# A change to a kernel

A Trainium2 kernel in raw Bass. Each change is traced through the code before it is run; then its result is given, and at the end why.

## The inputs

From the reference program:

~~~python
D_MODEL = 1024
BATCH = 1
SEQ = 512
DEPTH = 2
MIX_WIDTH = D_MODEL
ATTN_WIDTH = MIX_WIDTH // 2
POOL_WIDTH = MIX_WIDTH - ATTN_WIDTH
HEAD_DIM = 64
N_HEADS = ATTN_WIDTH // HEAD_DIM
N_KV_HEADS = 2
GROUP = N_HEADS // N_KV_HEADS
KV_WIDTH = N_KV_HEADS * HEAD_DIM
WINDOW = 128
BLOCK = 128
ROT_DIM = HEAD_DIM // 4
ROPE_THETA = 500000.0
POOL_WINDOWS = (2, 4, 8, 16)
N_POOL_GROUPS = len(POOL_WINDOWS)
POOL_GROUP_WIDTH = POOL_WIDTH // N_POOL_GROUPS
IN_WIDTH = ATTN_WIDTH + 2 * KV_WIDTH + POOL_WIDTH
D_FF = ((int(np.ceil(8 * D_MODEL / 3)) + 255) // 256) * 256
N_MOD = 6
EPS = 1e-6
NEG_INF = -1e30
DEPTH_2 = 1
HG_HEADS = 8
HG_DK = 128
HG_DV = D_MODEL // HG_HEADS
HG_DIM_K = HG_HEADS * HG_DK
HG_DIM_V = HG_HEADS * HG_DV
RET_HEADS = 4
RET_DK = 256
RET_DV = 256
RET_DIM_K = RET_HEADS * RET_DK
RET_DIM_V = RET_HEADS * RET_DV
ROPE_BASE = 10000.0
MAX_POS_OFFSET = 4096
CHUNK = 64
N_GROUPS = 4
EXPERTS_PER_GROUP = 8
N_EXPERTS = N_GROUPS * EXPERTS_PER_GROUP
def setup_inputs(seed=0):
    out = dict(first_inputs(seed))
    for name, value in second_inputs(seed + 1).items():
        if name != "x":
            out[name + "_2"] = value
    return out
def setup_inputs(seed=0):
    import zlib
    import numpy as np
    out = dict(_drawn_inputs(seed))
    spreads = {}
    factors = {'sinks': 2.987, 'b_group_2': 4.411, 'b_router_2': 2.768}
    for name, (base, spread) in spreads.items():
        noise = np.random.default_rng([zlib.crc32(name.encode()), seed]).standard_normal(out[name].shape)
        drawn = base * np.exp(spread * noise) if base else spread * noise
        out[name] = __import__('jax').numpy.asarray(drawn.astype(out[name].dtype))
    for name, factor in factors.items():
        out[name] = (out[name] * factor).astype(out[name].dtype)
    return out
~~~

## The kernel

This version passes the check below. Parts that the changes do not touch are left out, as marked.

~~~python
from contextlib import ExitStack
import concourse.bass as bass
import concourse.mybir as mybir
import numpy as np
from concourse.alu_op_type import AluOpType as ALU
F32 = mybir.dt.float32
I32 = mybir.dt.int32
F32R = mybir.dt.float32r
ACT = mybir.ActivationFunctionType
AXX = mybir.AxisListType.X
P = 128
D = 1024
KD = D // P
S = 512
# ... lines 15 to 79 left out
LINE = 32
# ... lines 81 to 141 left out
    dist = np.abs(np.arange(S + 3 * P)[None, :] - 3 * P - np.arange(P)[:, None])
    strip = gamma[:, None, None] ** dist[None] * np.where(dist == 0, 2.0, 1.0) * RDK ** -0.5
    c["iota"] = np.tile(np.arange(P, dtype=np.float32), (P, 1))
    p, n = np.arange(P)[:, None], np.arange(2 * T)[None, :]
    c["entries"] = np.concatenate([4 * S - 2 * (P * n + p), 4 * S + (p >= CAP)], 1).astype(np.float32)
    c["before"] = (np.arange(P)[:, None] < np.arange(P)[None, :]).astype(np.float32)
    c["decay"] = strip.astype(np.float32)
    return c
def laid_out(inputs):
    columns = lambda a: a.reshape(LAYERS, KD, P).transpose(2, 0, 1)
    rows = lambda *parts: np.repeat(np.concatenate(parts, 1).reshape(LAYERS, 4, 512), 32, 1)
    b = np.asarray(inputs["ada_b"])
    g = {n: np.asarray(inputs[n]) for n in ("g_pre_mix", "g_pre_ffn", "g_post_mix", "g_post_ffn")}
    vec = [np.stack([columns(b[:, c:c + D]), columns(b[:, c + D:c + 2 * D]), columns(g[n])], 2)
           for c, n in ((0, "g_pre_mix"), (3 * D, "g_pre_ffn"))]
    gate = np.stack([rows(b[:, 2 * D:3 * D], b[:, 5 * D:]), rows(g["g_post_mix"], g["g_post_ffn"])], 2)
    return {"mod_vec": np.ascontiguousarray(np.stack(vec, 2).reshape(P, -1)),
            "gate_vec": np.ascontiguousarray(gate.reshape(LAYERS, P, -1))}
def build(nc, A, K, out, stop=None):
    with ExitStack() as ctx:
        sems = {}
        def sem(name):
            if name not in sems:
                sems[name] = ctx.enter_context(nc.semaphore(name))
            return sems[name]
        arena_size = 53184
        arena_at = (nc.sbuf_base + 4 * LINE - 1) // (4 * LINE) * (4 * LINE)
        arena = ctx.enter_context(nc.sbuf_tensor("arena", [P, arena_size], F32))
        top = [0]
        def view(memory, at, shape):
            names = "abcd"[:len(shape)]
            return memory[:, at:at + int(np.prod(shape))].rearrange(
                f"p ({' '.join(names)}) -> p {' '.join(names)}", **dict(zip(names[1:], shape[1:])))
        split_parts = {}
        def view_r(at, shape):
            n = int(np.prod(shape))
            if (at, n) not in split_parts:
                split_parts[at, n] = nc.alloc_sbuf_tensor_at(f"split_{at}_{n}", [P, n], F32R, offset=arena_at + 4 * at)
            return view(split_parts[at, n], 0, shape)
        def take(*shape):
            at = top[0]
            top[0] += int(np.prod(shape))
            assert top[0] <= arena_size, top[0]
            return view(arena, at, shape)
        def align():
            top[0] = (top[0] + LINE - 1) // LINE * LINE
            return top[0]
        def take_split(*shape):
            at = align()
            take(2, *shape)
            return view_r(at, (2, *shape))
        psum = ctx.enter_context(nc.psum_tensor("psum", [P, 8, 512], F32))
        def bank(b):
            return psum[:, b, :]
        ring = [take(SLOT) for _ in range(RING)]
        x_at = top[0]
        x = take(T, D)
        hT_at = align()
        hT = take(KD, S)
        mixT = hT
        ident = take(P)
        eps = take(1)
        half = take(1)
        lnv, rstd = take(T), take(T)
        mx = take(2, HEADS)
        small_top = align()
        gate_m, gate_f = take(D), take(D)
        crep = take(KD, 32)
        mod_row = take(3, 512)
        gate_row = take(512)
        one_row = take(4, P)
        mod_vec = take(LAYERS, 2, 3, KD)
        mod_col = take(LAYERS, 2, 2, KD)
        cos1, sin1 = take(T, ROT_HALF), take(T, ROT_HALF)
        rt = [take(T, ROT_HALF) for _ in range(3)]
        ang_tmp = take(T, ROT_HALF)
        inv1 = take(ROT_HALF)
        pos_i, pos_f = take(T), take(T)
        sink, pscale = take(LAYERS, HEADS), take(LAYERS, POOL_G)
        ccol, csil = take(KD), take(KD)
# ... lines 222 to 228 stand in the diff
        full_row = view(arena, norm_at + 3 * D, (KD, P))
        sig = view(arena, norm_at, (2, 2, 512))
        region = top[0]
        mixer = take(2 * P + POOL_G * 3 * P)
        window = mixer[:, 0:2 * P]
        poolm = mixer[:, 2 * P:].rearrange("p (a b c) -> p a b c", a=POOL_G, b=3)
        b_in = take(IN_W)
        gate_vec = take(2, 512)
        assert top[0] <= region + KD * S
        top[0] = region + KD * S
        proj = take(T, IN_W)
        qkT = take(6, S)
        kdup = take(T, 2, 2, HD)
        probsT = take(HEADS, 2, P)
        pooled = take(2, S)
        mixer_top = top[0]
        hT_lo = [view_r(region + h * 4 * S, (4, S)) for h in range(2)]
        top[0] = region + KD * S
        actT_at = align()
        actT = take(KF, S)
        mlp_pieces = [view_r(at, (2, PIECE)) for at in (norm_at + 2 * D, align(), actT_at, actT_at + 2 * PIECE, actT_at + 4 * PIECE)]
        pieces_at = top[0]
        take(2, PIECE)
        mix_lo = [view_r(actT_at + 12 * S + h * 4 * S, (4, S)) for h in range(2)]
        IN_HI_AT = (actT_at + 20 * S, top[0], pieces_at, pieces_at + 2 * max(IN_WIDTHS))
        take(2 * max(IN_WIDTHS))
        rawT = view(arena, region + KD * S, (KD, S))
        part_tmp = view(arena, norm_at, (4, S))
        def in_piece(l, c, q):
            w, n = IN_WIDTHS[c], UNIT_AT["in", l, c] % RING
            at = n * SLOT + 2 * w * q
            return view(arena, at, (2, w)), view_r(IN_HI_AT[q], (2, w)), view_r(at, (2, w))
        rope_flat = probs.rearrange("p a b c -> p (a b c)")
        def rope_tile(a, i):
            n = 10 * ROT_HALF
            return rope_flat[:, (T * a + i) * n:(T * a + i + 1) * n].rearrange("p (h d) -> p h d", h=10)
        hT_hi = [view_r(hT_at + h * 4 * S, (4, S)) for h in range(2)]
        act_pieces = [view_r(hT_at + 2 * S * b, (2, S)) for b in range(4)]
        def mlp_at(p):
            return (p + 1) % 2 if p < MLP_PIECES - 4 else (2, 3, 4, 1)[p - MLP_PIECES + 4]
        def act_at(p):
            return (p + 1) % 2 if p < MLP_PIECES - 4 else (2, 3, 1, 0)[p - MLP_PIECES + 4]
        def hT_part(a, k):
            return (hT_hi, hT_lo)[a][k // 4][:, k % 4]
        def mix_part(a, k):
            return (hT_hi, mix_lo)[a][k // 4][:, k % 4]
        top[0] = small_top
        o_hg_at = top[0]
        o_hgT = take(HG, S)
        masks_at = top[0]
        masks = take(LEVELS, P)
        restart = take(S)
        ones = take(P)
        inv2 = take(1)
        hg_g, ret_g = take(HG), take(2 * RH)
        rope2_at = top[0]
        cos2, sin2 = take(S), take(S)
        heads_top = align()
        lb, one_lb, minus_lb = take(HG), take(HG), take(HG)
        align()
        sigs = take(4, S)
        q_h = take(S)
        k_h = take(2, S)
        lf = take(2, S)
        cum_f, cum_b, cumx_b = take(S), take(S), take(S)
        gate_h = take(2, S)
        vT, v_h = take(S), take(T, P)
        lev_e = take(2, 2, S)
        lev_qk = take(2, 2, S)
        xf_q, xf_k, xb_q, xb_k = (take(4, P) for _ in range(4))
        et_b = take(T)
        scoresT = take(T, S)
        osq, rs_h = take(S), take(S)
        diag = bass.AP(scoresT.tensor, scoresT.offset, [[arena_size, P], [S + P, T], [1, P]])
        hg_top = top[0]
        top[0] = heads_top
        o_retT = take(2 * RH, S)
        rq, rk = take(2, S), take(2, S)
        rv = take(T, RDK)
        rgate = take(2, 2, S)
# ... lines 309 to 315 left out
        ret_top = top[0]
        top[0] = heads_top + 8 * S
        merged_at = top[0]
        mergedT = take(KD, S)
        gsig_at = top[0]
# ... lines 321 to 323 left out
        ln1_at = align()
# ... lines 325 to 332 left out
        before = take(P)
# ... lines 334 to 367 left out
        align()
        w2_high_at = top[0]
        take(SLOT)
        assert top[0] <= arena_size, top[0]
# ... lines 372 to 797 left out
                pe.wait_ge(sem("hT_act"), 2 * (T * n + i) + h + 1)
                pe.wait_ge(sem("hT_dve"), 2 * (T * n + i) + h + 1)
# ... lines 800 to 813 left out
            pe.wait_ge(sem("t_half"), 1)
            to_features(0, T - 1, 0)
            first_modulation(1)
            pe.wait_ge(sem("t_half"), 2)
# ... lines 818 to 823 left out
                            pe.wait_ge(sem("hT_act"), k + 1)
                            pe.wait_ge(sem("hT_dve"), 2 * (k // 2 + 1))
# ... lines 826 to 842 left out
                            pe.wait_ge(sem("t_half"), 3)
# ... lines 844 to 1364 left out
                    act.wait_ge(sem("hT_dve"), 2 * (T * n + i))
# ... lines 1366 to 1373 left out
                        act.wait_ge(sem("t_half"), T * n + i + 1)
                    nc.scalar.activation(hT_hi[h][:, :, cols], full_row[:, 4 * h:4 * h + 4], ACT.Copy).then_inc(sem("hT_act"), 1)
# ... lines 1376 to 1401 left out
                    act.wait_ge(sem("t_half"), T)
                nc.scalar.activation(hT_hi[k // 4][:, k % 4], rawT[:, k], ACT.Identity, bias=mod_col[:, 0, 0, 0, k:k + 1],
                                     scale=mod_col[:, 0, 0, 1, k:k + 1]).then_inc(sem("hT_act"), 1)
# ... lines 1405 to 1849 left out
                              ).then_inc(sem("t_half"), 1)
# ... lines 1851 to 1855 left out
                    dve.wait_ge(sem("t_half"), T)
                    dve.wait_ge(sem("hT_dve"), 4)
# ... lines 1858 to 1861 left out
                dve.wait_ge(sem("hT_act"), 2 * q + 2)
                at = slice(2 * q % 4, 2 * q % 4 + 2)
                v.tensor_tensor(mix_lo[q // 2][:, at], part_tmp[:, at], hT_hi[q // 2][:, at].bitcast(F32), ALU.subtract
                                ).then_inc(sem("hT_dve"), 2)
# ... lines 1866 to 1879 left out
                    dve.wait_ge(sem("hT_dve"), 2 * (T * n + i))
# ... lines 1881 to 1883 left out
                    m.then_inc(sem("t_half"), 1) if k == KD - 1 else C.link(m)
                C.settle()
                dve.wait_ge(sem("t_half"), T * n + i + 1)
                for h in range(2):
                    dve.wait_ge(sem("hT_act"), 2 * (T * n + i) + h + 1)
                    m = v.tensor_tensor((hT_lo if which else mix_lo)[h][:, :, cols], full_row[:, 4 * h:4 * h + 4],
                                        hT_hi[h][:, :, cols].bitcast(F32), ALU.subtract)
                    m.then_inc(sem("hT_dve"), 1)
# ... lines 1892 to 1911 left out
                        dve.wait_ge(sem("hT_dve"), 2 * (T * (n + 1) + i))
                    elif i >= 2 and l + 1 < LAYERS:
                        dve.wait_ge(sem("hT_dve"), 2 * (T * (n + 1) + i - 1))
# ... lines 1915 to 2026 left out
                dve.wait_ge(sem("hT_dve"), 2 * T * (2 * l + 2))
# ... lines 2028 to 2601 left out
~~~

## The check

Each version is built for the chip and then run in the instruction-level simulator with its race detector on. The run must end, and the outputs must be finite and agree with the reference within bounds. A version can fail by a data race, a semaphore race, a deadlock, NaN or inf, wrong values, a read of memory that it has not written, or a refusal by the build. The simulator fills memory that was never written with NaN and refuses most reads of bytes that still belong to an earlier tile.

## Change 1, to the kernel above

~~~diff
--- before.py
+++ after.py
@@ -222,7 +222,7 @@
         ssq_pre, ssq_post, var, rstd_pre, rstd_post = (take(T) for _ in range(5))
         negm, den, esink, rsum = (take(2, HEADS) for _ in range(4))
         poolw = take(POOL_G, P)
-        norm_at = align()
+        norm_at = align() + LINE
         probs = take(2, HEADS, 2 * P)
         xr = view(arena, norm_at, (2, D))
         sq_junk, tmp_row = view(arena, norm_at + 2 * D, (D,)), view(arena, norm_at + 3 * D, (2, 512))
~~~

### Trace

1. Single hunk: `norm_at = align()` becomes `norm_at = align() + LINE`, with `LINE = 32`. `probs = take(2, HEADS, 2 * P)` still starts at `top[0]`, the aligned address; call it a. Views placed from `norm_at` move up 32 words (128 bytes): `xr`, `sq_junk`, `tmp_row`, `full_row`, `sig`, `part_tmp`, and `mlp_pieces[0]`. No semaphore, PSUM bank or shape is altered.

2. Space and alignment. `align()` sets `top[0]` and returns it; the added 32 is not stored there. Every `take` keeps its address and the arena total is unchanged, so the assertions hold. The shift is a whole LINE of fp32 words, so element alignment stays legal. The build has no new reason to refuse.

3. Where does the scratch end now? N_HEADS is 512/64 = 8. With HEADS = 8, `probs` holds 2·8·256 = 4096 words, so it covers [a, a+4096). Next, `full_row = view(arena, norm_at + 3 * D, (KD, P))` covers [a+32+3072, a+32+4096) = [a+3104, a+4128). Then `region = top[0]` is a+4096. Before the change `full_row` ended exactly at `region`; now 32 words lie beyond it. They are k = 7, columns 96 to 127.

4. Who else owns [region, region+32)? `window = mixer[:, 0:2 * P]` starts there, and so does `hT_lo = [view_r(region + h * 4 * S, (4, S)) ...]`. Thus `full_row[:, 7, 96:128]` has the same bytes as `hT_lo[0][:, 0, 0:32]`. `tmp_row`, also 1024 words at `norm_at + 3 * D`, gains the same tail.

5. Do the other views cross? `xr`, `sig` and `part_tmp` are 2048 words each from a+32, ending at a+2080. `sq_junk` ends at a+3104. All stay inside `probs`. `mlp_pieces[0]` starts at a+32+2048; PIECE's definition is left out, so its end is not fixed here.

6. Is the tail of `full_row` live when `hT_lo[0]` is written? Take the branch with `which` true, i = 0, base count T*n = b. DVE fills `full_row[:, 4:8]`, incrementing `t_half` at k = KD-1, then runs `C.settle()` and waits for `t_half`. ACT issues two copies, `hT_hi[h][:, :, cols]` from `full_row[:, 4 * h:4 * h + 4]`, each followed by `.then_inc(sem("hT_act"), 1)`.

7. DVE at h = 0 does `dve.wait_ge(sem("hT_act"), 2 * (T * n + i) + h + 1)`, which is 2b+1: only ACT's first copy is known to be complete. It then writes `hT_lo[0][:, :, 0:128]`, row 0 of which includes words region to region+31. ACT's second copy reads `full_row[:, 4:8]`, including k = 7, columns 96 to 127: those bytes. The wait proving that second copy done is 2b+2, and DVE reaches it only at h = 1, after issuing the write.

8. Does anything else order that pair? When i is not 0, ACT waits on `hT_dve` at 2·(T·n+i), meaning the previous trips, and it waits on `t_half`; neither makes its second read precede this trip's DVE write. ACT and DVE are separate engines ordered only by semaphores, as the Trainium skill's architecture page says. The read and write are therefore unordered.

9. Values suffer too. DVE at h = 1 reads `full_row[:, 4:8]` after its own h = 0 write replaced the k = 7 tail. At i = 1, filling `full_row` for the new columns overwrites the finished `hT_lo[0][:, 0, 0:32]` from trip 0. A middle trip i = 2 and the last, i = 3, repeat that overwrite; their own h = 0 writes go to columns 256 and 384 onward, clear of the tail. The race in step 7 belongs to i = 0.

10. With `which` false, the destination is `mix_lo` from `actT_at + 12 * S`, away from the tail, so that pass avoids the step 7 pair. The definition of `which` is left out, but `hT_lo` feeds `hT_part`, so the true branch has a consumer. Whether `window` is live under `tmp_row` depends on omitted lines.

11. Forecast: the 32 words past `probs` should give an unordered ACT read and DVE write on the first `which` trip. Damaged low parts are also expected, but the address conflict is met at the access itself, ahead of any output comparison. A data race ranks first, wrong values second.

Verdict before the run: it fails with a data race (chance of passing: 4 in 100).

### Result

The version failed with a data race.

~~~text
RaceCondition: Single-core race (core 0)
WRITE(split_34720_2048_49) without proper synchronization with prior op READ(arena) which is Activation instruction #114, but this WRITE is only synchronized with Activation instructions through #113.
Prior Instruction I-12348 : ACT Activation wait:S[t_half]>=5 out=[dt.float32r@split_22528_2048_59_set:[[2048, 128], [512, 4], [1, 128]]] in=[dt.float32@arena_set+34240:[[53184, 128], [1, 512]], 0, 1, 0] func=ActivationFunctionType.Copy  update:S[hT_act]++1
Current Instruction I-14884 : DVE TensorTensor wait:S[hT_act]>=9 out=[dt.float32r@split_34720_2048_49_set:[[2048, 128], [512, 4], [1, 128]]] in=[dt.float32@arena_set+33728:[[53184, 128], [1, 512]], dt.float32@split_20480_2048_58_set:[[2048, 128], [512, 4], [1, 128]]] op=AluOpType.subtract  update:S[hT_dve]++1
~~~

## Trying a fix

Steps 3, 4 and 7 found this fault. The prior READ, ACT #114, starts at 34240 and spans 512 words, ending at 34752; the WRITE goes to `split_34720_2048_49`, so 32 words are shared. DVE's wait for `hT_act` 9 covers #113 only. A later wait would leave step 9's overwriting; `region` must start LINE words higher.

~~~diff
--- before.py
+++ after.py
@@ -225,4 +225,5 @@
         norm_at = align() + LINE
         probs = take(2, HEADS, 2 * P)
+        take(LINE)
         xr = view(arena, norm_at, (2, D))
         sq_junk, tmp_row = view(arena, norm_at + 2 * D, (D,)), view(arena, norm_at + 3 * D, (2, 512))
~~~

The spare LINE puts `region` at 34752, exactly where `full_row` and `tmp_row` end, so scratch and `hT_lo` are disjoint again and `norm_at` keeps its shift. Everything placed from `region` moves up 32 words. With PIECE likely 1024 and the widest IN_WIDTHS likely 512, the first layout ends at 53184, exactly `arena_size`. The main risks are that total and changed overlaps with the second layout, whose left-out waits may fit the old borders. Chance of passing: 76 in 100.

The patched version passed the check.

The run confirms the cure: with `take(LINE)` the scratch tail lies in spare words, and `hT_lo[0]` starts after it. The patched version was not run on a chip. It adds no wait and keeps the shift of `norm_at`, at a price of 32 words. The forecast's PIECE of 1024 and width of 512 were guesses at left-out lines; the run shows that the space assertions hold, not that the total is exactly 53184.

## Why change 1 failed

The rule that decides the case is in the code and the message: when two engines use the same bytes of one arena through different views, and at least one of them writes, semaphore waits must order the two uses, directly or through a chain, because, as the Trainium skill's architecture page says, engines synchronise only through semaphores.

Before the change `full_row` ended exactly at `region`, so disjoint bytes protected these lines and the wait for ACT's first copy sufficed. A chip would be exposed to the same clash, though it was not run there.

The trace in hindsight. Steps 3, 4 and 7 decided it, and they hold: the tail past `region`, its match with `hT_lo[0]`, and the wait of 2b+1, with b = 4. The address 34720 also settles HEADS = 8 in step 3, which was assumed since HEADS is left out: `full_row` starts at 33728, so a is 33728 - 3072 - 32 = 30624, and 30624 + 4096 = 34720.

Step 9's corrupted values were not run to a comparison; the patched version lacks them, since `full_row` no longer reaches `hT_lo[0]`. The `mlp_pieces[0]` end in step 5 and `window` in step 10 rested on left-out lines; the result does not test them in the failing version.

To carry over. When a base address for overlaid views moves but the allocator's `top[0]` does not, recompute each view's end against the next owner's start, then check whether the waits there order the uses of the newly shared bytes, and whether either owner overwrites a value that the other still needs, which no later wait would repair here.
